# A change to a kernel

A Trainium2 kernel in Tile. Each change is traced through the code before it is run; then its result is given, and at the end why.

## The inputs

From the reference program:

~~~python
D_MODEL = 1024
BATCH = 1
SEQ = 1024
DEPTH = 1
SSD_D_INNER = 1024
SSD_HEAD_DIM = 64
SSD_HEADS = SSD_D_INNER // SSD_HEAD_DIM
SSD_GROUPS = 2
SSD_D_STATE = 128
SSD_CONV = 4
SSD_CHUNK = 128
SSD_CONV_DIM = SSD_D_INNER + 2 * SSD_GROUPS * SSD_D_STATE
SSD_NORM_EPS = 1e-5
DA_HEADS = 8
DA_HEAD_DIM = 64
DA_WIDTH = DA_HEADS * 2 * DA_HEAD_DIM
ROPE_THETA = 500000.0
ROPE_DIM = DA_HEAD_DIM // 4
Q_BLOCK = 128
SUBLN_EPS = 1e-5
D_FF = 2816
FFN_CONV = 3
N_BRANCH = 2
NORM_EPS = 1e-6
IN_SPLITS = (
    SSD_D_INNER,
    SSD_D_INNER + SSD_CONV_DIM,
    SSD_D_INNER + SSD_CONV_DIM + SSD_HEADS,
    SSD_D_INNER + SSD_CONV_DIM + SSD_HEADS + DA_WIDTH,
    SSD_D_INNER + SSD_CONV_DIM + SSD_HEADS + 2 * DA_WIDTH,
    SSD_D_INNER + SSD_CONV_DIM + SSD_HEADS + 3 * DA_WIDTH,
)
IN_WIDTH = SSD_D_INNER + SSD_CONV_DIM + SSD_HEADS + 3 * DA_WIDTH + N_BRANCH * D_MODEL
kernel_name = 'hybrid_ssd_diffattn_gated_convffn'
~~~

The reference program's inputs, by name, type and shape:

~~~text
x: float32 [1, 1024, 1024]
c: float32 [1, 1024]
w_ada: float32 [1, 1024, 6144]
b_ada: float32 [1, 6144]
pre_norm1_w: float32 [1, 1024]
w_in: float32 [1, 1024, 7696]
conv_ssd_w: float32 [1, 4, 1536]
conv_ssd_b: float32 [1, 1536]
dt_bias: float32 [1, 16]
a_log: float32 [1, 16]
d_skip: float32 [1, 16]
ssd_norm_w: float32 [1, 1024]
w_ssd_o: float32 [1, 1024, 1024]
lambda_q1: float32 [1, 64]
lambda_k1: float32 [1, 64]
lambda_q2: float32 [1, 64]
lambda_k2: float32 [1, 64]
subln_w: float32 [1, 128]
w_attn_o: float32 [1, 1024, 1024]
w_out: float32 [1, 1024, 1024]
post_norm1_w: float32 [1, 1024]
pre_norm2_w: float32 [1, 1024]
w_up: float32 [1, 1024, 5632]
conv_ffn_w: float32 [1, 3, 5632]
conv_ffn_b: float32 [1, 5632]
w_down: float32 [1, 2816, 1024]
post_norm2_w: float32 [1, 1024]
~~~

## The kernel

This version passes the check below. Parts that the changes do not touch are left out, as marked.

~~~python
import math
from collections import deque
from contextlib import ExitStack
import numpy as np
import concourse.bass as bass
import concourse.tile as tile
from concourse import mybir
from concourse._compat import with_exitstack
F32 = mybir.dt.float32
F32R = mybir.dt.float32r
AF = mybir.ActivationFunctionType
ALU = mybir.AluOpType
AX = mybir.AxisListType
P = 128
D = 1024
S = 1024
HALF = 512
KD = D // P
NH = 16
# ... lines 20 to 22 left out
LAM_INIT = 0.8 - 0.6 * math.exp(-0.3 * 0)
NEG = -1.0e30
V_B1S, V_B1C, V_PN1, V_CW, V_CB, V_SUB, V_FW, V_FB = 0, 8, 16, 24, 72, 84, 85, 217
# ... lines 26 to 32 stand in the diff
        self.free_list = list(range(n))
        self.of = {}
    def get(self, name, dtype=F32, shape=(P, D)):
        k = self.free_list.pop(0)
        t = self.pool.tile(list(shape), dtype, tag=f"s{k}", name=name, bufs=1)
        self.of[id(t)] = (k, t)
        return t
# ... lines 40 to 45 left out
    def put(self, *tiles):
# ... lines 47 to 64 stand in the diff
        return pmm.tile([P, 2, HALF], F32, tag="mm", name=name, bufs=2)
    def ps_wa(name):
        return pp.tile([P, HALF], F32, tag="wa", name=name, bufs=2)
    def ps_wb(name):
        return pp.tile([P, HALF], F32, tag="wb", name=name, bufs=1)
    def ps_wc(name):
        return pp.tile([P, HALF], F32, tag="wc", name=name, bufs=1)
    def split(hi, lo, raw):
        A.activation(hi, raw, AF.Copy)
        V.tensor_tensor(lo, raw, hi.bitcast(F32), op=ALU.subtract)
    def load_block(ap, name):
        raw = wp.tile([P, KD, P], F32, tag="wraw", name=f"{name}_raw", bufs=3)
        SP.dma_start(raw.rearrange("p k c -> p (k c)"), ap)
        hi = wp.tile([P, KD, P], F32R, tag="whi", name=f"{name}_hi", bufs=4)
        lo = wp.tile([P, KD, P], F32R, tag="wlo", name=f"{name}_lo", bufs=4)
        split(hi, lo, raw)
        return hi, lo
    def load_moving(src, k0, nk, c0, w, name):
        raw = wp.tile([P, nk, w], F32, tag="wraw", name=f"{name}_raw", bufs=3)
        SP.dma_start(raw, src[k0 * P : (k0 + nk) * P, c0 : c0 + w].rearrange("(k p) c -> p k c", p=P))
        hi = wp.tile([P, nk, w], F32R, tag="whi", name=f"{name}_hi", bufs=4)
        lo = wp.tile([P, nk, w], F32R, tag="wlo", name=f"{name}_lo", bufs=4)
# ... lines 87 to 90 left out
        for i, ((lh, ll), (rh, rl)) in enumerate(pairs):
# ... lines 92 to 98 left out
    def dump(name, ap):
        if dbg is not None and name in dbg:
            SP.dma_start(dbg[name], ap)
    xts = [SL.get(f"xt{i}") for i in range(8)]
# ... lines 103 to 117 stand in the diff
        G.tensor_tensor(dst, dst, nhalf[:, : dst.shape[-1]], op=ALU.pow)
    scl = const("scl", [P, KD])
    A.activation(scl, cT, AF.Silu)
    hT = [[new_hl(f"hT{k}_{h}") for h in range(2)] for k in range(KD)]
    ss1 = const("ss1", [P, 8])
    rs1 = const("rs1", [P, 8])
    diag = SL.get("diag", F32, (P, 8, P))
    crow = SL.get("crow")
    adat = [[SL.get(f"ada{s}{n}") for n in "ac"] for s in range(3)]
    rrow = SL.get("rrow", F32, (P, 2, HALF))
    raw3 = SL.get("wf3_raw", F32, (P, KD, P))
    KH = KD // 2
# ... lines 130 to 142 left out
        A.activation(junk_a, xts[i], AF.Square, accum_out=ss1[:, i : i + 1])
    def dot(out, in0, in1, junk, first=0.0):
        V.tensor_tensor_reduce(out=junk, in0=in0, in1=in1, scale=1.0, scalar=first, op0=ALU.mult, op1=ALU.add, accum_out=out)
# ... lines 146 to 170 left out
    def high_h(k, half, src=None):
        xh, hi = xh_of(k, half), hT[k][half][:, 0, :]
# ... lines 173 to 181 left out
    raw0 = [wp.tile([P, KD, P], F32, tag="wraw", name=f"wf{b}_raw", bufs=3) for b in range(3)] + [raw3]
    w0 = [[wp.tile([P, KD, P], F32R, tag=f"w{n}", name=f"wf{b}_{n}", bufs=4) for n in ("hi", "lo")] for b in range(NF)]
# ... lines 184 to 194 left out
    def products(k, half, blocks=range(NF)):
# ... lines 196 to 203 left out
        for _ in range(n):
# ... lines 205 to 207 left out
        gw[j] = wp.tile([P, KD, P], F32, tag="wraw", name=f"wgs{j}_raw", bufs=3)
        SP.dma_start(gw[j].rearrange("p k c -> p (k c)"), a["w_gate"][j])
    def gate_split(j, own=False):
# ... lines 211 to 213 left out
            hi, lo = [wp.tile([P, KD, P], F32R, tag=f"w{n}", name=f"wgs{j}_{n}", bufs=4) for n in ("hi", "lo")]
# ... lines 215 to 217 left out
    def pair_sum(n, k):
# ... lines 219 to 225 left out
        else:
            V.scalar_tensor_tensor(part(r21, k), part(r21, k), col(k + KH), part(r22, k), op0=ALU.add, op1=ALU.subtract)
    order = (("b11", "X"), ("b21", "Z"), ("t2", "X"), ("t1", "Y"), ("t3", "X"), ("b22", "Y"), ("t4", "X"))
    pairs = [("gs", 4, 5), ("rope", 0, 0), ("gs", 6, 7), ("rope", 1, 1), ("gs", 8, 9), ("qk", 2, 2), ("gs", 10, 11)]
    pairs += [("qk", 3, 3), ("gs", 12, 13), ("gs", 14, 15)] + [("xbc", b, b + 1) for b in range(2, 12, 2)]
    HX = {"b11": [hT[k][0] for k in range(KH)], "b21": [hT[k + KH][0] for k in range(KH)], "b22": [hT[k + KH][1] for k in range(KH)]}
# ... lines 232 to 239 stand in the diff
    gsd = [dp.tile([P, S], F32, tag=f"gsd{j}", name=f"gsd{j}") for j in range(8)]
    gad = [dp.tile([P, S], F32, tag=f"gad{j}", name=f"gad{j}") for j in range(8)]
    msd = [dp.tile([P, S], F32, tag=f"msd{j}", name=f"msd{j}") for j in range(8)]
    atd = [dp.tile([P, S], F32, tag=f"atd{j}", name=f"atd{j}") for j in range(8)]
    x1d = [dp.tile([P, D], F32, tag=f"x1d{i}", name=f"x1d{i}") for i in range(8)]
# ... lines 245 to 251 stand in the diff
    kld = dp.tile([2, 64, 8, S], F32, tag="kld", name="kld")
    acd = dp.tile([1, 8, NH, P], F32, tag="acd", name="acd")
    rowd = [dp.tile([1, D], F32, tag=f"rowd{i}", name=f"rowd{i}") for i in range(2)]
    xcd = dp.tile([P, 8, KD, P], F32, tag="xcd", name="xcd")
    h12d = [dp.tile([P, S], F32, tag=f"h12d{k}", name=f"h12d{k}") for k in range(KH)]
    def store_qk(kind, b, hi, lo, tok=slice(0, S)):
        hi, lo = [t if t is None else t.bitcast(F32) for t in (hi, lo)]
# ... lines 259 to 265 left out
        while r < P:
            m, d0 = divmod((b - 2) * P + r, 48)
            n = min(48 - d0, P - r)
            pieces.append((m, 16 + d0, r, n))
            r += n
        for m, d0, r, n in pieces:
            for src, dst, dd in ((hi, qd, 0), (lo, qd, 64)) if kind == "w_q" else ((hi, khd, 0), (lo, kld, 0)):
                SP.dma_start(dst[m // 8, dd + d0 : dd + d0 + n, m % 8, tok], src[r : r + n, :])
    def gate_out(ps, half, dst, vev):
# ... lines 275 to 298 stand in the diff
    def x_load():
# ... lines 300 to 303 left out
        src = {"gs": ("w_gate", "w_gate"), "xbc": ("w_xbc", "w_xbc"), "qk": ("w_q", "w_k"), "rope": ("w_q", "w_k")}[kind]["fv".index(n)]
        t = xw[n, m] = wp.tile([P, 2, KH, P], F32, tag="wraw", name=f"xw{n}{m}", bufs=3)
# ... lines 306 to 316 left out
        t = xhl[m, p] = wp.tile([P, 2, KH, P], F32R, tag=("whi", "wlo")[i % 2], name=f"xw{m}_{order[p][0]}", bufs=4)
# ... lines 318 to 322 left out
        (a11, a12), (a21, a22) = [[xw[n, m][:, h] for h in range(2)] for n in "fv"]
        (s2, s1), (s3, s4) = [[t[:, h] for h in range(2)] for t in sab]
        o, x_, y_, op = ((s1, a21, a22, ALU.add), (s2, s1, a11, ALU.subtract), (s3, a11, a21, ALU.subtract), (s4, a12, s2, ALU.subtract))[i]
        V.tensor_tensor(o, x_, y_, op=op)
# ... lines 327 to 333 left out
        n, bk = order[p]
        o, t = xbank[m][bk], xhl[m, p]
        first = p in (0, 1, 3)
# ... lines 337 to 342 left out
    n_ada, n_ald = 0, 0
    adac = const("adac", [P, 4 * KD])
    gcol = const("gcol", [P, 2 * KD])
# ... lines 346 to 356 left out
        src = ada_of.pop(n_ada)
# ... lines 358 to 421 left out
    def gate_half(j, half):
        ps = ps_wa(f"gs{j}_{half}")
        block_half(ps, gw[j], hT, half)
        return ps
    def hi_of(n, k, src):
# ... lines 427 to 460 stand in the diff
        load_x(3)
# ... lines 462 to 548 left out
        for n, (k, half) in enumerate(units):
# ... lines 550 to 583 left out
            if n == 6:
                for j in range(KH):
# ... lines 586 to 594 stand in the diff
        cgv = [None, [SL.get(f"xc{n}1") for n in "gv"]]
        pair_sum("t2", 3)
        pg = gate_half(2, 0)
        gate_out(pg0[1], 1, gsd[0], vev)
        hi_of("t2", 3, r22)
        lo_of("t2", 1, r22)
# ... lines 601 to 605 left out
        for half in range(2):
# ... lines 607 to 647 left out
        evs_x = [SL.get(f"xevs{i}", F32, (P, 2, HALF)) for i in range(2)]
        SL.put(*b12)
        cgv[0] = [SL.get(f"xc{n}0") for n in "gv"]
# ... lines 651 to 654 left out
        def ps_x(i, name):
            return pmx.tile([P, HALF], F32, tag=f"x{i}", name=name, bufs=1)
        for m, (kind, *_) in enumerate(pairs):
# ... lines 658 to 663 left out
            for p in range(7):
# ... lines 665 to 692 left out
                    V.tensor_tensor(cv[:, HALF:], bank["X"], ev_[:, 0, :], op=ALU.add)
# ... lines 694 to 696 left out
                    V.tensor_tensor(cg[:, HALF:], bank["Y"], ev_[:, 1, :], op=ALU.add)
# ... lines 698 to 705 left out
                if p in ada_at.get(m, ()):
# ... lines 707 to 709 left out
                    if m == 1 and p == 6:
                        SL.put(*adas)
                        rop.extend(SL.get(n) for n in ("ropc", "rops"))
# ... lines 713 to 727 stand in the diff
                        z_split(0)
                    elif p == 5:
                        z_sum(0, 0)
# ... lines 731 to 747 stand in the diff
        t0 = f(sp0_)
        t1 = sp1_
        x_ = f(dtr)
        A.activation(aexp, rows[:, R_AL : R_AL + NH], AF.Exp)
        V.scalar_tensor_tensor(t0, x_, -1.0, x_, op0=ALU.mult, op1=ALU.min)
# ... lines 753 to 755 left out
        V.tensor_scalar(t1, t0, 2.0, None, op0=ALU.add)
# ... lines 757 to 759 left out
        V.tensor_tensor(t0, t0, t1, op=ALU.mult)
        yield
        V.tensor_tensor(t1, t0, t0, op=ALU.mult)
# ... lines 763 to 771 left out
        V.tensor_tensor(dtf, dtf, t0, op=ALU.mult)
        yield
        V.scalar_tensor_tensor(dtf, x_, 0.0, dtf, op0=ALU.max, op1=ALU.add)
        yield
# ... lines 776 to 782 stand in the diff
        A.activation(f(ea), f(acum), AF.Exp)
        A.activation(f(cd), pa[:, CH : 2 * CH], AF.Exp)
        V.tensor_tensor(f(dte), pa[:, CH : 2 * CH], f(acum), op=ALU.subtract)
        A.activation(f(dte), f(dte), AF.Exp)
# ... lines 787 to 793 stand in the diff
        SP.dma_start(acd[0].rearrange("c h l -> h c l"), at_[:NH, :].rearrange("h (c l) -> h c l", l=P))
        SL.put(at_)
    RH = NH // 2
    def load_decay(u):
        if u < 16:
            c, g = divmod(u, 2)
# ... lines 800 to 806 stand in the diff
        if own is not None:
            hi, lo = own
        else:
            hi = wp.tile([P, 2, HALF], F32R, tag="whi", name=f"wv{vh}_{kp}_hi", bufs=4)
            lo = wp.tile([P, 2, HALF], F32R, tag="wlo", name=f"wv{vh}_{kp}_lo", bufs=4)
        wv[vh, kp] = hi, lo
# ... lines 813 to 818 left out
    dec = None
    def ada_end():
        vcol = lambda v0: vec[:, v0 : v0 + KD]
        V.scalar_tensor_tensor(a2c, a2c, 1.0, vcol(V_PN2), op0=ALU.add, op1=ALU.mult)
# ... lines 823 to 871 stand in the diff
        for _ in range(n):
            next(dec, None)
# ... lines 874 to 876 left out
    def new_b12(ks):
        for k in ks:
# ... lines 879 to 884 stand in the diff
        z_split(3)
# ... lines 886 to 892 stand in the diff
        ada_end()
        z_mms(0, 2)
        z_keep(0, "X", 1)
# ... lines 896 to 899 left out
        z_load("a11", 1)
        z_load("a21", 1)
        z_mms(0, 3)
        z_keep(0, "Y", 0)
        z_split(6)
        z_load("a12", 1)
# ... lines 906 to 984 stand in the diff
    BT, CT = [xbcT[8], xbcT[9]], [xbcT[10], xbcT[11]]
# ... lines 986 to 994 left out
    ssy = const("ssy", [P, 8, 2])
# ... lines 996 to 1002 left out
        for _ in range(min(n, len(bg))):
# ... lines 1004 to 1010 left out
        for vh in range(2):
# ... lines 1012 to 1042 left out
        was[n] = wp.tile([P, 4, QW], F32, tag="wraw", name=f"was{n}", bufs=3)
# ... lines 1044 to 1049 left out
        a11, a21, a22, a12 = (t[:, i, :] for i in range(4))
        V.tensor_tensor(a22, a21, a22, op=ALU.add)
        V.tensor_tensor(a21, a11, a21, op=ALU.subtract)
        V.tensor_tensor(a11, a22, a11, op=ALU.subtract)
        V.tensor_tensor(a12, a12, a11, op=ALU.subtract)
# ... lines 1055 to 1064 left out
    def fill(n):
        for _ in range(n):
            next(stream, None)
# ... lines 1068 to 1110 left out
        py = ps_wb(f"py{c}_{g}")
# ... lines 1112 to 1172 left out
            raws[n] = wp.tile([P, KD, P], F32, tag="wraw", name=f"{kind}{j}_raw", bufs=3)
            SP.dma_start(raws[n].rearrange("p k c -> p (k c)"), a[kind][j])
    def split_later(n):
# ... lines 1176 to 1178 left out
        raw = raws.pop(n)
        hi = wp.tile([P, KD, P], F32R, tag="whi", name=f"{kind}{j}_hi", bufs=4)
        lo = wp.tile([P, KD, P], F32R, tag="wlo", name=f"{kind}{j}_lo", bufs=4)
# ... lines 1182 to 1197 left out
    with tc.manual_schedule(engines={EN.PE, EN.DVE, EN.Activation, EN.SP}):
        chunk_in(0)
        fill(2)
# ... lines 1201 to 1210 stand in the diff
        V.tensor_tensor(nlam, lams[:, 1:2], lams[:, 0:1], op=ALU.subtract)
        V.tensor_scalar(nlam, nlam, -LAM_INIT, None, op0=ALU.add)
        subw = const("subw", [P, 1])
        V.tensor_scalar(subw, vec[:, V_SUB : V_SUB + 1], 1.0 - LAM_INIT, None, op0=ALU.mult)
        load_z(0)
        fill(6)
        for u in range(16):
            nxt = u + 1 < 16
# ... lines 1219 to 1268 left out
    vt = [SL.take(t, f"vt{i}", F32, (P, 8, P)) for i, t in enumerate((M[1], yt[2]))]
    thl = [[SL.get(f"tq{n}{i}", F32R) for n in ("hi", "lo")] for i in range(2)]
    pt_ = [[SL.get(f"p{b}_{s}") for s in range(2)] for b in range(2)]
    mw = SL.get("mw")
    ssum = const("ssum", [P, 2, 2])
    nmx = const("nmx", [P, 2, 2])
# ... lines 1275 to 1280 stand in the diff
            V.scalar_tensor_tensor(lo, ps, qscale[kind], hi.bitcast(F32), op0=ALU.mult, op1=ALU.subtract)
            store_qk(kind, b, hi, lo, slice(half * HALF, (half + 1) * HALF))
            finished.add(("low", kind, b, half))
        lows.append(f_)
# ... lines 1285 to 1293 left out
    def load_yT(k, half):
        SL.put(hT[k][half])
        yT[k][half] = new_hl(f"yT{k}_{half}")
        SP.dma_start(yT[k][half].bitcast(F32), ytd[:, 2 * k : 2 * k + 2, half * HALF : (half + 1) * HALF])
# ... lines 1298 to 1305 left out
    def dense_stream():
        for i, (n, half) in enumerate(units):
# ... lines 1308 to 1323 left out
            for k in range(KD):
# ... lines 1325 to 1327 left out
                T.matmul(ps, w[1][:, k, :], xh_, start=False, stop=(k == KD - 1))
# ... lines 1329 to 1336 stand in the diff
                gated(j, half, ps)
# ... lines 1338 to 1359 left out
    def fill(n):
        for _ in range(n):
            next(stream, None)
    items = [(j, i) for j in range(8) for i in range(8)]
    def masked_min(sc, L, col):
        V.tensor_tensor_reduce(out=sc, in0=sc, in1=mw[:, S - L :], scale=1.0, scalar=3.0e38, op0=ALU.add, op1=ALU.min, accum_out=col)
    def scores(t, behind=None):
        j, i = items[t]
        emitted["scores"] += 1
        qs_, ks_, kl = qst[j % 2], kst[j % 2], klo[j % 2]
# ... lines 1370 to 1377 stand in the diff
            sc = ps_mm(f"sc{j}_{i}")
            for s in range(2):
                mms(sc[:, s, :], s)
            if behind is not None:
                behind()
# ... lines 1383 to 1389 stand in the diff
            behind()
        for s in range(2):
            sc = scs[s]
            masked_min(sc[:, :L], L, nmx[:, bq, s : s + 1])
            if s == 0:
                A.activation(pr[s][:, :L], sc[:, :L], AF.Exp, scale=-1.0, bias=nmx[:, bq, s : s + 1], accum_out=ssum[:, bq, s : s + 1])
        return sc
    def probs(t, sc, n_bg):
        i = items[t][1]
        L, bq = (i + 1) * P, i % 2
        pr = pt_[bq]
# ... lines 1401 to 1412 left out
        for n0 in range(0, L, HALF):
            ksl = slice(n0, min(L, n0 + HALF))
            V.scalar_tensor_tensor(pr[0][:, ksl], pr[1][:, ksl], coef[:, bq : bq + 1], pr[0][:, ksl], op0=ALU.mult, op1=ALU.add)
    def transposes(t, k0):
        j, i = items[t]
        nk = min(4, i + 1 - k0)
# ... lines 1419 to 1425 left out
    def values(t, k0, at, nk):
        j, i = items[t]
        grp, qi = divmod(i, 4)
# ... lines 1429 to 1433 left out
    def norm_o(j, grp):
        po, r0 = po_of[j, grp], rsm[:, grp, :, 0]
        A.copy(ob, po)
        def first():
            V.tensor_tensor(sqt, r0, r0, op=ALU.mult)
            V.tensor_tensor(sqt, sqt, sso, op=ALU.mult)
# ... lines 1440 to 1446 stand in the diff
        bg.extendleft([(("norm", j, grp), second), (None, lambda: None), (None, lambda: None), (None, first), (None, lambda: None), (None, squares)])
    def out_o(j, grp):
        need(("norm", j, grp))
        ptr = ps_wb(f"ot{j}_{grp}")
        for qi in range(4):
            T.transpose(ptr[:, qi * P : (qi + 1) * P], ob[:, qi, :], ident)
# ... lines 1453 to 1455 left out
        A.activation(oe, ptr, AF.Copy, scale=subw)
# ... lines 1457 to 1466 left out
    def a_sum(n, k):
        x_, y_ = [quarter(q, k) for q in minus[n]]
        V.tensor_tensor(quarter(homes[n], k), x_, y_, op=ALU.subtract)
# ... lines 1470 to 1484 left out
        for _ in range(min(n, len(prep))):
# ... lines 1486 to 1494 left out
        t = aw[kind, m] = wp.tile([P, 2, KH, P], F32, tag="wraw", name=f"wao{kind}{m}", bufs=3)
# ... lines 1496 to 1514 left out
        t = ahl[m, p] = wp.tile([P, 2, KH, P], F32R, tag=("whi", "wlo")[n_ahl % 2], name=f"wao{m}_{order[p][0]}", bufs=4)
        n_ahl += 1
        split(t[:, 0], t[:, 1], a_left(m, p))
    def a_mms(m, p, ks=range(KH)):
        n, bk = order[p]
        o, t = abank[m][bk], ahl[m, p]
        first = p in (0, 1, 3)
# ... lines 1522 to 1528 left out
    def gate_in(m, half=0):
# ... lines 1530 to 1533 left out
    def gate_c(j, half, src=None):
# ... lines 1535 to 1550 left out
    with tc.manual_schedule(engines={EN.PE, EN.DVE, EN.Activation, EN.Pool}):
        for n in range(NFIRST - 6):
            fill(1)
            if n == 1:
# ... lines 1555 to 1561 stand in the diff
                turn_y(7, 1, ps_wc)
# ... lines 1563 to 1565 left out
        osb = SL.get("osb", F32, (P, 2, 4, P))
        ob, oe = osb[:, 0], osb[:, 1].rearrange("p q d -> p (q d)")
# ... lines 1568 to 1570 left out
        fill(6)
        pend = None
        for t, (j, i) in enumerate(items):
            quota = (j * sum(share) + sum(share[: i + 1])) * nfill // (8 * sum(share)) - done
            done += quota
# ... lines 1576 to 1601 stand in the diff
                SL.put(*qst[0], *kst[0], *klo[0], vt[0])
                for r in range(2):
                    r_get(r, 0)
# ... lines 1605 to 1611 stand in the diff
                pend = (j, i // 4)
            elif i % 4 == 2:
                pend = None
        SL.put(*pt_[0], *qst[1], *kst[1], *klo[1], *pt_[1], vt[1], *aTs, mw)
# ... lines 1616 to 1697 left out
            V.tensor_tensor(mraw[2 * m + 1][:, H1], abank[m]["X"], evq(m, 0), op=ALU.add)
# ... lines 1699 to 1708 left out
            V.tensor_tensor(mraw[2 * m][:, H1], abank[m]["Y"], evq(m, 1), op=ALU.add)
# ... lines 1710 to 1719 left out
            raw = wp.tile([P, 2, HALF], F32, tag="wraw", name=f"wo1_{kp}_raw", bufs=3)
# ... lines 1721 to 1760 left out
                    V.tensor_tensor(mv[:, H1], bank["X"], evq(m, 0), op=ALU.add)
                    aw_split(m + 1, 1)
                else:
                    V.tensor_tensor(mg[:, H1], bank["Y"], evq(m, 1), op=ALU.add)
# ... lines 1765 to 1802 left out
        a11, a12, a21, a22 = ra[:, 0], ra[:, 1], rb[:, 0], rb[:, 1]
        V.tensor_tensor(a22, a21, a22, op=ALU.add)
        V.tensor_tensor(a21, a11, a21, op=ALU.subtract)
        V.tensor_tensor(a11, a22, a11, op=ALU.subtract)
        V.tensor_tensor(a12, a12, a11, op=ALU.subtract)
        for i, (x_, y_) in enumerate(((a11, a22), (a21, a12))):
# ... lines 1809 to 1814 left out
    order = (("b11", "X"), ("b21", "Z"), ("t2", "X"), ("t1", "Y"), ("t3", "X"), ("b22", "Y"), ("t4", "X"))
# ... lines 1816 to 1823 left out
        for _ in range(n):
# ... lines 1825 to 1828 left out
            t = wt[kind, m] = wp.tile([P, 2, KH, P], F32, tag="wraw", name=f"wu{kind}{m}", bufs=3)
# ... lines 1830 to 1855 left out
            t = wp.tile([P, 2, KH, P], F32R, tag=("whi", "wlo")[i % 2], name=name, bufs=4)
# ... lines 1857 to 1867 left out
        (a11, a12), (a21, a22) = [[wt[n, m][:, h] for h in range(2)] for n in "fv"]
# ... lines 1869 to 1988 left out
    with tc.manual_schedule(engines={EN.PE, EN.DVE, EN.Activation, EN.Pool}):
# ... lines 1990 to 2198 left out
        def left_part(p, kp):
# ... lines 2200 to 2202 left out
            nk = min(2, KF - 2 * kp)
# ... lines 2204 to 2209 left out
            src = gld[n] if n[0] == "a" else gld["s12" if n in ("s1", "s2") else "s34"][:, :, 1 - int(n[1]) % 2, :]
            SP.dma_start(st[:, :nk], src[:, 2 * kp : 2 * kp + nk, :])
            split(hi[:, :nk], lo[:, :nk], st[:, :nk])
        def right_part(p, kp):
            n = downs[p][1]
            nk = min(2, KF - 2 * kp)
            if n[0] == "b":
# ... lines 2217 to 2225 stand in the diff
            return hi, lo
        def down_mms(p, kp, q):
            rn, bk = downs[p][1:]
            more = rn in ("t2", "t3", "t4", "b22")
            o = dbank[bk][q]
# ... lines 2231 to 2238 left out
        wd = {}
# ... lines 2240 to 2382 left out
def host_arrays(i):
# ... lines 2384 to 2389 left out
    z, xbc, dtc, q, k, v, gates = np.split(w_in, [1024, 2560, 2576, 3600, 4624, 5648], axis=1)
# ... lines 2391 to 2398 left out
    rows = np.concatenate([f("dt_bias"), f("a_log"), f("d_skip"), f("lambda_q1"), f("lambda_k1"), f("lambda_q2"), f("lambda_k2")])[None]
# ... lines 2400 to 2405 left out
    return {
        "x": np.ascontiguousarray(i["x"])[0],
        "cT": np.ascontiguousarray(np.ascontiguousarray(i["c"])[0].reshape(8, 128).T),
        "w_ada": np.ascontiguousarray(f("w_ada")[:, 2048:].reshape(1024, 4, 8, 128).transpose(1, 2, 3, 0)),
        "w_ada1": np.ascontiguousarray(f("w_ada")[:, :2048].reshape(1024, 2, 8, 128).transpose(2, 1, 3, 0)),
        "xT": np.ascontiguousarray(np.ascontiguousarray(i["x"])[0].T).reshape(8, 128, 1024),
        "vec": np.ascontiguousarray(vec),
# ... lines 2413 to 2419 stand in the diff
        "w_gate": blocks(gates),
# ... lines 2421 to 2442 left out
~~~

## The check

Each version is built for the chip and then run in the instruction-level simulator with its race detector on. The run must end, and the outputs must be finite and agree with the reference within bounds. A version can fail by a data race, a semaphore race, a deadlock, NaN or inf, wrong values, a read of memory that it has not written, or a refusal by the build. The simulator fills memory that was never written with NaN and refuses most reads of bytes that still belong to an earlier tile. Tile gives a tile its slot at its first write; tiles of one tag take their slots in the order in which the code first writes them, while other ready work may be reordered; a deadlock over slots is found when the kernel is built. The race detector takes semaphore waits and drains, with what follows from them, as order. Queue order serves between TensorE's matmuls and transposes, except in the row-tile case below; on another engine it does not order a compute instruction's write after an earlier compute instruction's read, whatever the distance. It also counts as data races, when nothing orders them, two engines on one PSUM bank and 32-partition quadrant, reads included; two matmuls from different row tiles of one tiling mode into one bank and quadrant; and two Pool instructions in which different Q7 cores both read or both write the same 16 partitions, the cores being counted from each operand's start partition. A wait on an engine's compute instruction covers its earlier compute instructions. Most reads of SBUF or PSUM bytes last written under another tensor's name are refused, padding included.

## Change 1, to the kernel above

~~~diff
--- before.py
+++ after.py
@@ -26,7 +26,7 @@
 V_BA, V_PN2, V_PO1, V_PO2 = 261, 293, 301, 309
 NVEC = 317
 R_DTB, R_AL, R_DS, R_LAM = 0, 16, 32, 48
-NROW = 48 + 256
+NROW = 48
 class Slots:
     def __init__(self, pool, n):
         self.pool = pool
@@ -47,18 +47,27 @@
         for t in tiles:
             k, _ = self.of.pop(id(t))
             self.free_list.append(k)
+class Ring:
+    def __init__(self, pool):
+        self.pool = pool
+    def tile(self, shape, dtype, **kw):
+        n = math.prod(shape[1:])
+        t = self.pool.tile([P, D + 64], dtype, **kw)[:, :n]
+        return t.rearrange("p (a b) -> p a b", b=shape[2]) if len(shape) == 3 else t.rearrange("p (a b c) -> p a b c", b=shape[2], c=shape[3])
 @with_exitstack
 def kernel_body(ctx: ExitStack, tc: tile.TileContext, a: dict, out: bass.AP, dbg=None):
     nc = tc.nc
     V, A, G, T, SP = nc.vector, nc.scalar, nc.gpsimd, nc.tensor, nc.sync
+    cq = ctx.enter_context(tc.tile_pool(name="cq", bufs=1))
+    wp = Ring(ctx.enter_context(tc.tile_pool(name="wp", bufs=1)))
+    sp = ctx.enter_context(tc.tile_pool(name="sp", bufs=1))
     cp = ctx.enter_context(tc.tile_pool(name="cp", bufs=1))
-    wp = ctx.enter_context(tc.tile_pool(name="wp", bufs=1))
-    sp = ctx.enter_context(tc.tile_pool(name="sp", bufs=1))
     pp = ctx.enter_context(tc.tile_pool(name="pp", bufs=1, space=bass.MemoryType.PSUM))
     dp = ctx.enter_context(tc.tile_pool(name="dp", bufs=1, space=bass.MemoryType.DRAM))
     SL = Slots(sp, NSLOT)
     def const(name, shape, dtype=F32):
-        return cp.tile(shape, dtype, tag=name, name=name)
+        pool = cq if name in ("cT", "nhalf", "aexp", "ident", "adac", "gcol", "ssy") else cp
+        return pool.tile(shape, dtype, tag=name, name=name)
     pairs_of_banks = ExitStack()
     pmm = pairs_of_banks.enter_context(tc.tile_pool(name="pmm", bufs=1, space=bass.MemoryType.PSUM))
     def ps_mm(name):
@@ -103,15 +112,16 @@
     def load_x(i):
         SP.dma_start(xts[i], a["x"][i * P : (i + 1) * P, :])
     cT = const("cT", [P, KD])
+    nhalf = const("nhalf", [P, 8])
+    aexp = const("aexp", [P, NH])
+    ident = const("ident", [P, P])
+    ones = const("ones", [P, P])
     SP.dma_start(cT, a["cT"])
     load_x(0)
-    ident = const("ident", [P, P])
     SP.dma_start(ident, a["ident"])
     load_x(1)
     vec = const("vec", [P, NVEC])
-    ones = const("ones", [P, P])
     V.memset(ones, 1.0)
-    nhalf = const("nhalf", [P, 8])
     V.memset(nhalf, -0.5)
     def rstd_of(dst, ss, mean_scale, eps):
         V.tensor_scalar(dst, ss, mean_scale, eps, op0=ALU.mult, op1=ALU.add)
@@ -232,8 +242,6 @@
     b12 = [hT[k][1] for k in range(KH)]
     qscale = {"w_q": -0.125, "w_k": 1.0}
     rows = const("rows", [P, NROW])
-    tri = const("tri", [P, P])
-    maskbig = const("maskbig", [P, P])
     zdh = [dp.tile([P, 4, D], F32, tag=f"zd{h}", name=f"zd{h}") for h in range(2)]
     vd = [dp.tile([P, D], F32, tag=f"vd{i}", name=f"vd{i}") for i in range(8)]
     ytd = dp.tile([P, 2 * KD, S], F32, tag="ytd", name="ytd")
@@ -245,7 +253,7 @@
     KF = NFF // 2
     gld = {n: dp.tile([P, KF, HALF], F32, tag=f"gld_{n}", name=f"gld_{n}") for n in ("a11", "a12", "a22")}
     gld |= {n: dp.tile([P, KF, 2, HALF], F32, tag=f"gld_{n}", name=f"gld_{n}") for n in ("s12", "s34")}
-    wtd = [dp.tile([P, KF, 2, HALF], F32, tag=f"wtd_{i}", name=f"wtd_{i}") for i in range(2)]
+    wtd = [dp.tile([P, KF, HALF], F32, tag="wtd_0", name="wtd_0"), dp.tile([P, KF, 2, HALF], F32, tag="wtd_1", name="wtd_1")]
     wsa = [[dp.tile([P, 2, HALF], F32, tag=f"wsa{m}_{i}", name=f"wsa{m}_{i}") for i in range(2)] for m in range(4)]
     qd = dp.tile([2, P, 8, S], F32, tag="qd", name="qd")
     khd = dp.tile([2, 64, 8, S], F32, tag="khd", name="khd")
@@ -275,24 +283,40 @@
         e = vev[:, half, :]
         A.activation(e, ps, AF.Tanh, scale=0.5)
         SP.dma_start(dst[:, half * HALF : (half + 1) * HALF], e)
-    ZW = (D + NH) // 4
+    ZW = (264, 256)
     zleft, zop = {}, {}
     def z_load(n, g):
-        kh, h = int(n[2]) - 1, int(n[1]) - 1
-        c0 = 2 * ZW * h + ZW * g
-        t = zxr.rearrange("p (k c) -> p k c", c=ZW) if n == "a22" else wp.tile([P, KH, ZW], F32, tag="wraw", name=f"wz{n}{g}", bufs=3)
-        SP.dma_start(t, a["w_zdt"][kh * HALF : (kh + 1) * HALF, c0 : c0 + ZW].rearrange("(k p) c -> p k c", p=P))
+        kh, h, w = int(n[2]) - 1, int(n[1]) - 1, ZW[g]
+        c0 = 2 * ZW[0] * g + w * h
+        src = a["w_zdt"][kh * HALF : (kh + 1) * HALF, c0 : c0 + w].rearrange("(k p) c -> p k c", p=P)
+        if n == "a22":
+            t = [z22[i][:, :, :w] for i in range(2)]
+            for i in range(2):
+                SP.dma_start(t[i], src[:, 2 * i : 2 * i + 2, :])
+        else:
+            whole = wp.tile([P, KH, w], F32, tag="wraw", name=f"wz{n}{g}", bufs=3)
+            SP.dma_start(whole, src)
+            t = [whole]
         zleft[n, g] = t
     def z_sum(i, g):
         a11, a12, a21, a22 = (zleft[n, g] for n in ("a11", "a12", "a21", "a22"))
         o, x_, y_, op = ((a21, a21, a22, ALU.add), (a11, a21, a11, ALU.subtract), (a21, a22, a11, ALU.subtract), (a12, a12, a11, ALU.subtract))[i]
-        V.tensor_tensor(o, x_, y_, op=op)
+        if i % 2:
+            V.tensor_tensor(o[0], x_[0], y_[0], op=op)
+            return
+        for h in range(2):
+            ks = slice(2 * h, 2 * h + 2)
+            piece = lambda t: t[h] if len(t) == 2 else t[0][:, ks]
+            V.tensor_tensor(piece(o), piece(x_), piece(y_), op=op)
     def z_split(i):
         g, p = divmod(i, 7)
-        n = order[p][0]
-        hi = wp.tile([P, KH, ZW], F32R, tag="whi", name=f"wz{g}{n}_hi", bufs=4)
-        lo = wp.tile([P, KH, ZW], F32R, tag="wlo", name=f"wz{g}{n}_lo", bufs=4)
-        split(hi, lo, zleft[("a11", "a12", "a11", "a21", "a21", "a12", "a22")[p], g])
+        n, w = order[p][0], ZW[g]
+        hi = wp.tile([P, KH, w], F32R, tag="whi", name=f"wz{g}{n}_hi", bufs=4)
+        lo = wp.tile([P, KH, w], F32R, tag="wlo", name=f"wz{g}{n}_lo", bufs=4)
+        src = zleft[("a11", "a12", "a11", "a21", "a21", "a12", "a22")[p], g]
+        for h, t in enumerate(src):
+            ks = slice(KH // len(src) * h, KH // len(src) * (h + 1))
+            split(hi[:, ks], lo[:, ks], t)
         zop[i] = hi, lo
     xw, xhl, xbank = {}, {}, {}
     x_loads = [(n, m) for m in range(len(pairs)) for n in "fv"]
@@ -427,34 +451,33 @@
         A.activation(HX[n][k][:, 0, :], part(src, k), AF.Copy)
     def lo_of(n, k, src):
         V.tensor_tensor(HX[n][k][:, 1, :], part(src, k), HX[n][k][:, 0, :].bitcast(F32), op=ALU.subtract)
-    wdr = []
-    wset = lambda k: wdr[1] if k == 9 else wdr[0]
+    wdr = [None] * 2
+    dn_set = {0: 0, 1: 0} | {k: k % 2 for k in range(2, 7)} | {7: 0, 8: 0, 9: 1, 10: 0}
+    def new_wdr(i, name):
+        wdr[i] = [SL.get(f"{name}{j}", F32, (P, 2, HALF)) for j in range(2)]
     def down_load(k, i):
         r0 = (k + KF * i) * P
-        SP.dma_start(wset(k)[i].rearrange("p h c -> p (h c)"), a["w_down"][r0 : r0 + P, :])
-    def down_sum(k, i):
-        (b11, b12), (b21, b22) = [(t[:, 0, :], t[:, 1, :]) for t in wset(k)]
-        o, x_, y_ = ((b11, b12, b11), (b12, b22, b12), (b22, b22, b11), (b21, b21, b22))[i]
-        V.tensor_tensor(o, x_, y_, op=ALU.subtract)
-        if i % 2 == 1:
-            SP.dma_start(wtd[i // 2][:, k, :, :], wset(k)[i // 2])
-    n_dn, n_dl = 0, 0
-    dn_loads = [(k, i) for k in (0, 1, 2, 3, 4, 5, 6, 7, 8, 10) for i in range(2)]
+        SP.dma_start(wdr[dn_set[k]][i].rearrange("p h c -> p (h c)"), a["w_down"][r0 : r0 + P, :])
+    n_dn = 0
     def down(what):
-        nonlocal n_dn, n_dl
+        nonlocal n_dn
         for x_ in what:
-            if x_ == "s":
-                down_sum(*divmod(n_dn, 4))
-                n_dn += 1
-            else:
-                down_load(*dn_loads[n_dl])
-                n_dl += 1
-    down_at = {(2, 4): "l", (2, 6): "l", (3, 2): "s", (3, 3): "s", (3, 4): "s", (3, 5): "l", (3, 6): "s", (4, 0): "l", (4, 1): "s", (4, 2): "s", (4, 3): "s"}
-    down_at |= {(4, 4): "ls", (4, 5): "l", (4, 6): "s", (5, 0): "s", (5, 2): "s", (5, 4): "s"}
-    down_at |= {(9, 4): "l", (9, 5): "l", (10, 2): "s", (10, 3): "s", (10, 4): "s", (10, 5): "ls", (10, 6): "l"}
-    for m in (11, 12, 13):
-        down_at |= {(m, 1): "s", (m, 2): "s", (m, 3): "s", (m, 4): "ls", (m, 5): "l"}
-    down_at |= {(14, 1): "s", (14, 2): "s"}
+            if isinstance(x_, tuple):
+                down_load(*x_)
+                continue
+            k, i = divmod(n_dn, 3)
+            n_dn += 1
+            (b11, b12), (b21, b22) = [(t[:, 0, :], t[:, 1, :]) for t in wdr[dn_set[k]]]
+            o, x_, y_ = ((b11, b12, b11), (b22, b22, b11), (b21, b21, b22))[i]
+            V.tensor_tensor(o, x_, y_, op=ALU.subtract)
+            if i == 0:
+                SP.dma_start(wtd[0][:, k], b11)
+            elif i == 2:
+                SP.dma_start(wtd[1][:, k], wdr[dn_set[k]][1])
+    down_at = {(2, 4): [(0, 0)], (2, 6): [(0, 1)], (3, 2): "s", (3, 3): "s", (3, 4): "s", (3, 5): [(1, 0)], (4, 0): [(1, 1)], (4, 2): "s", (4, 4): "s", (4, 6): "s"}
+    down_at |= {(9, 4): [(2, 0)], (9, 5): [(2, 1)], (10, 3): ["s", (3, 0)], (10, 4): ["s", (3, 1)], (10, 6): ["s", (4, 0)]}
+    for m in range(11, 15):
+        down_at |= {(m, 0): ["s"] + [(m - 7, 1)] * (m > 10 and m < 14), (m, 3): "s", (m, 6): ["s"] + [(m - 6, 0)] * (m < 13)}
     EN = mybir.EngineType
     with tc.manual_schedule(engines={EN.PE, EN.DVE, EN.Activation, EN.SP}):
         load_x(2)
@@ -586,9 +609,7 @@
                     SP.dma_start(h12d[j], b12[j].rearrange("p h t -> p (h t)").bitcast(F32))
             if n == 9:
                 x_load()
-        SP.dma_start(rows, a["rows"].broadcast_to([P, NROW]))
-        SP.dma_start(tri, a["tri"])
-        SP.dma_start(maskbig, a["maskbig"])
+        SP.dma_start(rows, a["rows"][:, :NROW].broadcast_to([P, NROW]))
         x_load()
         SL.put(diag, *[t for p_ in adat for t in p_], rrow, raw3, *xT.values())
         vev1 = SL.get("vev1", F32, (P, 2, HALF))
@@ -713,15 +734,15 @@
                         swt.extend(SL.get(f"sw{n}") for n in range(2))
                         SP.dma_start(rop[0], a["ropc"])
                         SP.dma_start(rop[1], a["rops"])
-                if (m, p) in ((2, 4), (9, 4)):
-                    wdr[:] = [[SL.get(f"wdr0{j}", F32, (P, 2, HALF)) for j in range(2)]]
+                if (m, p) in ((2, 4), (9, 4), (10, 3)):
+                    new_wdr(int(m == 10), f"wdr{m}")
                 down(down_at.get((m, p), ""))
-                if (m, p) == (5, 6):
-                    SL.put(*wdr[0])
+                if (m, p) in ((5, 1), (14, 2)):
+                    SL.put(*wdr[int(m == 14)])
                 if last:
                     if p == 3:
                         SL.put(*sab)
-                        zxr = SL.get("zxr", F32, (P, KH * ZW))
+                        z22 = [SL.get(f"z22{i}", F32, (P, 2, HALF)) for i in range(2)]
                     for n in {1: ("a11",), 2: ("a21",), 3: ("a12", "a22")}.get(p, ()):
                         z_load(n, 0)
                     if p == 4:
@@ -731,17 +752,17 @@
                         z_split(1)
         m = len(pairs) - 1
         A.copy(cgv[m % 2][1][:, :HALF], xbank[m]["X"])
-        SL.put(*evs_x, *cgv[(m - 1) % 2])
-    zev = [SL.get(f"zev{i}", F32, (P, 4, ZW)) for i in range(2)]
-    zout = [SL.get(f"zout{i}", F32, (P, 4, ZW)) for i in range(2)]
+        SL.put(*evs_x, *cgv[(m - 1) % 2], *wdr[0])
+    zev = [[SL.get(f"zev{i}{j}", F32, (P, 2, ZW[0])) for j in range(2)] for i in range(2)]
     sm1 = SL.get("sm1", F32, (P, 8, 8, NH))
     sm2 = SL.get("sm2", F32, (P, 1024))
     dtr, dt, la, acum, ea, cd, dte, sp0_ = (sm1[:, n] for n in range(8))
     sp1_ = sm2[:, 256:384]
     cbm = sm2[:, 384:640].rearrange("p (g l) -> p g l", g=2)
     btok = sm2[:, 640:896].rearrange("p (g l) -> p g l", g=2)
-    growt = sm2[:, :P]
-    aexp = const("aexp", [P, NH])
+    growt = cbm[:, 0]
+    tri = sm2[:, 896:1024]
+    lamr = sm2[:, :256]
     CH = 8 * NH
     f = lambda t: t.rearrange("p c h -> p (c h)")
     def decays_a():
@@ -776,7 +797,7 @@
         V.scalar_tensor_tensor(la, dt, -1.0, aexp[:, None, :].broadcast_to([P, 8, NH]), op0=ALU.mult, op1=ALU.mult)
         yield
     def decays_b():
-        pa = ps_x(1, "acum_ps")
+        pa = ps_x(0, "acum_ps")
         T.matmul(pa[:, :CH], tri, f(la), start=True, stop=True)
         T.matmul(pa[:, CH : 2 * CH], ones, f(la), start=True, stop=True)
         V.tensor_copy(f(acum), pa[:, :CH])
@@ -787,7 +808,7 @@
     def decays_c():
         at_ = SL.get("acs")
         for half in range(2):
-            pt = ps_x((3, 1)[half], f"acT_ps{half}")
+            pt = ps_x(2 + half, f"acT_ps{half}")
             for q in range(4):
                 T.transpose(pt[:NH, q * P : (q + 1) * P], acum[:, 4 * half + q, :], ident)
             V.tensor_copy(at_[:NH, half * HALF : (half + 1) * HALF], pt[:NH, :])
@@ -800,7 +821,7 @@
             SP.dma_start(M[u % 3], acd[:, c, g * RH : (g + 1) * RH, :].broadcast_to([P, RH, P]))
     wv = {}
     def fetch_v(vh, kp):
-        raw = zxr[:, :D].rearrange("p (k c) -> p k c", c=HALF) if (vh, kp) == (0, 3) else wp.tile([P, 2, HALF], F32, tag="wraw", name=f"wv{vh}_{kp}_raw", bufs=3)
+        raw = z22[0] if (vh, kp) == (0, 3) else wp.tile([P, 2, HALF], F32, tag="wraw", name=f"wv{vh}_{kp}_raw", bufs=3)
         SP.dma_start(raw, a["w_v"][2 * kp * P : (2 * kp + 2) * P, vh * HALF : (vh + 1) * HALF].rearrange("(k p) c -> p k c", p=P))
         return raw
     def split_v(vh, kp, raw, own=None):
@@ -823,49 +844,53 @@
         V.scalar_tensor_tensor(gcol[:, :KD], adac[:, :KD], 0.5, vcol(V_PO1), op0=ALU.mult, op1=ALU.mult)
         V.tensor_tensor(gcol[:, KD:], adac[:, 3 * KD :], vcol(V_PO2), op=ALU.mult)
     def ada_turn():
-        pr = ps_wb("adat")
+        pr = ps_wc("adat")
         T.transpose(pr[: 2 * KD, :P], gcol, ident)
         V.tensor_copy(growt[: 2 * KD, :], pr[: 2 * KD, :P])
         for n in range(2):
             SP.dma_start(rowd[n].rearrange("o (k p) -> (o k) p", p=P), growt[n * KD : (n + 1) * KD, :])
     last_pair = len(pairs) - 1
     zbank = {}
-    def z_banks(g, bk, p, qs=range(4)):
-        own = (lambda q: ps_x((0, 2, 3, 1)[q], f"z{g}{p}_{q}")) if (bk == "X") == (g == 0) else (lambda q: (ps_wa, ps_wa, ps_wb, ps_wc)[q](f"z{g}{p}_{q}"))
-        for q in qs:
-            zbank[g, bk, q] = own(q)[:, :ZW]
-    def z_mms(g, p, qs=range(4)):
+    def z_mms(g, p):
         n, bk = order[p]
         bk = "X" if bk == "X" else "Y"
         first = p in (0, 1, 3)
-        if first:
-            z_banks(g, bk, p, qs)
         wh, wl = zop[7 * g + p]
-        for q in qs:
-            o = zbank[g, bk, q]
+        for q in range(4):
+            if first:
+                name = f"z{g}{p}_{q}"
+                if (bk == "X") == (g == 0):
+                    zbank[g, bk, q] = ps_x((0, 2, 3)[q], name) if q < 3 else ps_wb(name)
+                else:
+                    zbank[g, bk, q] = ps_x(1, name) if q == 2 else (ps_wa, ps_wc, None, ps_wa)[q](name)
+            o = zbank[g, bk, q][:, : ZW[g]]
             tsl = slice(q * P, (q + 1) * P)
             for k in range(KH):
                 xh_, xl_ = HX[n][k][:, 0, tsl], HX[n][k][:, 1, tsl]
                 T.matmul(o, xh_, wh[:, k, :], start=(k == 0 and first), stop=False, skip_group_check=not first)
                 T.matmul(o, xh_, wl[:, k, :], start=False, stop=False, skip_group_check=not first)
                 T.matmul(o, xl_, wh[:, k, :], start=False, stop=(k == KH - 1), skip_group_check=not first)
-    def z_keep(g, bk, e, qs=range(4)):
-        for q in qs:
-            A.copy(zev[e][:, q, :], zbank[g, bk, q])
-    def z_out(g, h, half, bk, e, o):
-        t = zout[o]
+    def z_keep(g, bk, e):
+        w = ZW[g]
+        for q in range(4):
+            A.copy(zev[e][q // 2][:, q % 2, :w], zbank[g, bk, q][:, :w])
+    def z_out(g, h, half, bk, e, plain=False):
+        w = ZW[g]
         lo = NH if g == 0 and h == 0 else 0
-        for q in range(4):
-            if e is None:
-                A.activation(t[:, q, :], zbank[g, bk, q], AF.Silu)
-            else:
-                V.tensor_tensor(t[:, q, :], zbank[g, bk, q], zev[e][:, q, :], op=ALU.add)
-        if lo:
-            V.tensor_tensor(dtr[:, 4 * half : 4 * half + 4, :], t[:, :, :NH], rows[:, None, R_DTB : R_DTB + NH].broadcast_to([P, 4, NH]), op=ALU.add)
-        if e is not None:
-            A.activation(t[:, :, lo:], t[:, :, lo:], AF.Silu)
-        z0 = 2 * ZW * h + ZW * g + lo - NH
-        SP.dma_start(zdh[half][:, :, z0 : z0 + ZW - lo], t[:, :, lo:])
+        z0 = 504 * h + 248 * g
+        for i in range(2):
+            t = zev[e][i]
+            for q in (2 * i, 2 * i + 1):
+                d, src = t[:, q % 2, :w], zbank[g, bk, q][:, :w]
+                if plain:
+                    A.activation(d, src, AF.Silu)
+                else:
+                    V.tensor_tensor(d, src, d, op=ALU.add)
+            if lo:
+                V.tensor_tensor(dtr[:, 4 * half + 2 * i : 4 * half + 2 * i + 2, :], t[:, :, :NH], rows[:, None, R_DTB : R_DTB + NH].broadcast_to([P, 2, NH]), op=ALU.add)
+            if not plain:
+                A.activation(t[:, :, lo:w], t[:, :, lo:w], AF.Silu)
+            SP.dma_start(zdh[half][:, 2 * i : 2 * i + 2, z0 : z0 + w - lo], t[:, :, lo:w])
     def run_decays(n):
         nonlocal dec
         dec = dec or decays_a()
@@ -879,6 +904,8 @@
             hT[k][1] = new_hl(f"b12_{k}")
             SP.dma_start(hT[k][1].rearrange("p h t -> p (h t)").bitcast(F32), h12d[k])
     with tc.manual_schedule(engines={EN.PE, EN.DVE, EN.Activation, EN.SP}):
+        SP.dma_start(tri, a["tri"])
+        SP.dma_start(lamr, a["rows"][:, R_LAM : R_LAM + 256].broadcast_to([P, 256]))
         z_mms(0, 0)
         z_sum(1, 0)
         z_split(2)
@@ -886,7 +913,7 @@
         z_keep(0, "X", 0)
         posts(0)
         z_mms(0, 1)
-        z_out(0, 0, 0, "Y", 0, 0)
+        z_out(0, 0, 0, "Y", 0)
         z_sum(2, 0)
         z_split(4)
         posts(1)
@@ -906,79 +933,76 @@
         z_load("a22", 1)
         posts(5, 6, 7)
         SL.put(*cgv[last_pair % 2])
-        down("ss")
+        new_wdr(0, "wdrz")
+        down([(7, 0), (7, 1)])
         z_mms(0, 4)
-        z_out(0, 1, 1, "X", 0, 1)
+        z_out(0, 1, 1, "X", 0)
         z_split(7)
-        down("ll")
         z_mms(0, 5)
-        z_out(0, 0, 1, "Y", 1, 0)
+        z_out(0, 0, 1, "Y", 1)
         z_split(8)
         z_sum(0, 1)
         down("s")
         z_mms(0, 6)
-        z_out(0, 1, 0, "X", None, 1)
+        z_out(0, 1, 0, "X", 0, True)
         z_sum(1, 1)
         z_split(9)
-        run_decays(10)
+        run_decays(12)
+        down(["s", (8, 0)])
         z_mms(1, 0)
-        z_keep(1, "X", 0)
+        z_keep(1, "X", 1)
         z_split(10)
         z_sum(3, 1)
         v_raw.append(fetch_v(0, 0))
-        run_decays(11)
+        run_decays(12)
+        assert next(dec, None) is None
+        down("s")
         z_mms(1, 1)
-        z_out(1, 0, 0, "Y", 0, 0)
-        run_decays(5)
+        z_out(1, 0, 0, "Y", 1)
+        decays_b()
         z_sum(2, 1)
         z_split(11)
+        down([(8, 1)])
         v_raw.append(fetch_v(0, 1))
         z_mms(1, 2)
-        z_keep(1, "X", 1)
-        assert next(dec, None) is None
-        decays_b()
+        z_keep(1, "X", 0)
+        decays_c()
         z_split(12)
         SL.put(*HX["t2"])
-        wdr.append([SL.get(f"wdr1{j}", F32, (P, 2, HALF)) for j in range(2)])
-        down_load(9, 0)
-        down("sss")
+        new_wdr(1, "wdry")
+        down([(9, 0), (9, 1), "s", "s"])
         v_raw.append(fetch_v(0, 2))
-        z_mms(1, 3, (0, 1))
-        decays_c()
-        z_mms(1, 4, (0, 1))
-        z_keep(1, "Y", 0, (0, 1))
-        z_mms(1, 3, (2, 3))
-        z_keep(1, "Y", 0, (2, 3))
+        z_mms(1, 3)
+        z_keep(1, "Y", 1)
         z_split(13)
         v_raw.append(fetch_v(0, 3))
         SL.put(*HX["t1"])
         xch = [SL.get(f"xch{i}", F32, (P, KD, P)) for i in range(2)]
         zown = [SL.get(f"zown{n}", F32R, (P, 2, HALF)) for n in range(2)]
-        M = [SL.get(f"M{n}", F32, (P, NH // 2, P)) for n in range(3)]
+        M = [SL.get(f"M{n}", F32, (P, RH, P)) for n in range(3)]
         SP.dma_start(xch[0], xcd[:, 0])
-        down_load(9, 1)
-        down("ll")
-        z_mms(1, 4, (2, 3))
-        z_out(1, 1, 1, "X", 0, 1)
+        down(["s", (10, 0)])
+        z_mms(1, 4)
+        z_out(1, 1, 1, "X", 1)
         split_v(0, 0, v_raw.pop(0), zown)
-        down("ss")
+        down(["s", "s", (10, 1)])
         SL.put(*HX["t3"])
         for n in range(3):
             load_decay(n)
         SP.dma_start(xch[1], xcd[:, 1])
         z_mms(1, 5)
-        z_out(1, 0, 1, "Y", 1, 0)
+        z_out(1, 0, 1, "Y", 0)
         split_v(0, 1, v_raw.pop(0))
         split_v(0, 2, v_raw.pop(0))
         down("ss")
         new_b12((0, 1))
         z_mms(1, 6)
-        z_out(1, 1, 0, "X", None, 1)
+        z_out(1, 1, 0, "X", 1, True)
         split_v(0, 3, v_raw.pop(0))
-        down("ssss")
+        down("ss")
         new_b12((2, 3))
-    assert n_ada == 32 and n_dn == 4 * KF
-    SL.put(*HX["t4"], *zev, *zout, zxr, *wdr[0], *wdr[1])
+    assert n_ada == 32 and n_dn == 3 * KF
+    SL.put(*HX["t4"], *zev[0], *zev[1], *z22, *wdr[0], *wdr[1])
     singles.close()
     pairs_of_banks = ExitStack()
     pmm = pairs_of_banks.enter_context(tc.tile_pool(name="pmm2", bufs=1, space=bass.MemoryType.PSUM))
@@ -1201,10 +1225,10 @@
         chunk_decay(0)
         chunk_mask(0, 0)
         chunk_mask(0, 1)
-        lamt = sm2[:, :P].rearrange("p (a d) -> p a d", d=64)
+        rl = lamr.rearrange("p (a b d) -> p a b d", a=2, b=2)
+        lamt = rl[:, :, 0, :]
         lams = const("lams", [P, 2])
         nlam = const("nlam", [P, 1])
-        rl = rows[:, R_LAM : R_LAM + 256].rearrange("p (a b d) -> p a b d", a=2, b=2)
         V.tensor_tensor(lamt, rl[:, :, 0, :], rl[:, :, 1, :], op=ALU.mult)
         V.reduce_sum(lams, lamt, axis=AX.X)
         A.activation(lams, lams, AF.Exp)
@@ -1275,6 +1299,7 @@
     rsm = const("rsm", [P, 2, 4, 2])
     coef = const("coef", [P, 2])
     sso = const("sso", [P, 4])
+    sqj = const("sqj", [P, P])
     sqt = const("sqt", [P, 4])
     def low_part(kind, b, half, ps, hi, lo):
         def f_():
@@ -1329,8 +1354,8 @@
                 r = (8 * (i - 12) + k) % 32
                 if 12 <= i < 16 and r % 4 == 3:
                     load_yT(r // 4, 0)
-                elif 16 <= i < 19 and r % 3 == 2:
-                    load_yT(r // 3, 1)
+                elif 16 <= i < 18 and r % 2 == 1:
+                    load_yT(r // 2, 1)
                 if k < KD - 1:
                     yield
             if kind == "w_ssd_o":
@@ -1370,8 +1395,8 @@
         L, bq, tsl = (i + 1) * P, i % 2, slice(i * P, (i + 1) * P)
         pr = pt_[bq]
         def mms(sc, s):
-            for n0 in range(0, L, HALF):
-                n1 = min(L, n0 + HALF)
+            cuts = [0, 2 * P, L] if L == HALF + P else [*range(0, L, HALF), L]
+            for n0, n1 in zip(cuts, cuts[1:]):
                 T.matmul(sc[:, n0:n1], qs_[s][:, tsl], ks_[s][:, n0:n1], start=True, stop=False)
                 T.matmul(sc[:, n0:n1], qs_[s][:, tsl], kl[s][:, n0:n1], start=False, stop=True)
         if L <= HALF:
@@ -1383,7 +1408,8 @@
             for s in range(2):
                 masked_min(sc[:, s, :L], L, nmx[:, bq, s : s + 1])
             return sc
-        scs = [ps_mm(f"sc{j}_{i}_{s}").rearrange("p h t -> p (h t)") for s in range(2)]
+        lead = 2 * P if L == HALF + P else 0
+        scs = [ps_mm(f"sc{j}_{i}_{s}").rearrange("p h t -> p (h t)")[:, lead:] for s in range(2)]
         for s in range(2):
             mms(scs[s], s)
         if behind is not None:
@@ -1440,7 +1466,7 @@
             rstd_of(sqt, sqt, 1.0 / P, 1e-5)
         def squares():
             for qi in range(4):
-                A.activation(osb[:, 1, qi, :], ob[:, qi, :], AF.Square, accum_out=sso[:, qi : qi + 1])
+                A.activation(sqj, ob[:, qi, :], AF.Square, accum_out=sso[:, qi : qi + 1])
         def second():
             V.tensor_tensor(sqt, sqt, r0, op=ALU.mult)
             V.tensor_tensor(ob, ob, sqt[:, :, None].broadcast_to([P, 4, P]), op=ALU.mult)
@@ -1555,7 +1581,7 @@
                 turn_y(6, 1, ps_wc)
                 load_heads(0)
                 V.memset(mw[:, : S - P], 0.0)
-                V.tensor_copy(mw[:, S - P :], maskbig)
+                SP.dma_start(mw[:, S - P :], a["maskbig"])
             elif n == 8:
                 turn_y(7, 0)
             elif n == 9:
@@ -1576,26 +1602,29 @@
             f1 = (quota + 1) // 2
             nxt = t + 1 < len(items)
             x = {}
+            early = {0: 1, 1: 1, 2: 1, 3: 2, 4: 2, 7: 2}.get(i, 0) if nxt else 0
             def first_turn():
+                fill(1 if early else 0 if nxt else 2)
                 x[0] = transposes(t, 0)
             if nxt:
                 sc = scores(t + 1, first_turn)
             else:
                 first_turn()
-            fill(f1)
             f2 = (quota - f1 + 1) // 2
+            fill(f1 - (early == 1))
             if i >= 4:
                 x[4] = transposes(t, 4)
             if nxt:
                 probs(t + 1, sc, 2)
             run_bg(1)
             values(t, 0, *x[0])
-            fill(f2)
+            f3 = quota - f1 - f2
+            fill(f2 - (early == 2) + (f3 if i == 6 else 0))
             if i % 4 == 2 and pend is not None:
                 out_o(*pend)
             if i >= 4:
                 values(t, 4, *x[4])
-            fill(quota - f1 - f2)
+            fill(0 if i == 6 else f3)
             run_bg(1)
             emitted["values"] += 1
             if t == 55:
@@ -1605,7 +1634,7 @@
                 r_get(1, KH - 1, False)
             elif 56 < t < 63:
                 prepare(1)
-            if j < 7 and i == (4 if j == 0 else 3):
+            if j < 7 and i == (3 if j == 0 else 2):
                 load_heads(j + 1)
             if i % 4 == 3:
                 norm_o(j, i // 4)
@@ -2217,9 +2246,16 @@
                 r, c = int(n[1]) - 1, int(n[2]) - 1
                 return load_moving(a["w_down"], r * KF + 2 * kp, nk, c * HALF, HALF, f"wd{n}_{kp}")
             raw = wp.tile([P, 2, HALF], F32, tag="wraw", name=f"wd{n}_{kp}_raw", bufs=3)
-            i = int(n[1]) - 1
-            r, c = ((0, 0), (1, 1), (0, 1), (1, 0))[i]
-            SP.dma_start(raw[:, :nk], wtd[r][:, 2 * kp : 2 * kp + nk, c, :])
+            if n == "t3":
+                top = wp.tile([P, 2, HALF], F32, tag="wraw", name=f"wd{n}_{kp}_top", bufs=3)
+                for r, t in enumerate((top, raw)):
+                    r0 = (r * KF + 2 * kp) * P
+                    SP.dma_start(t[:, :nk], a["w_down"][r0 : r0 + nk * P, HALF:].rearrange("(k p) c -> p k c", p=P))
+                V.tensor_tensor(raw[:, :nk], raw[:, :nk], top[:, :nk], op=ALU.subtract)
+            elif n == "t1":
+                SP.dma_start(raw[:, :nk], wtd[0][:, 2 * kp : 2 * kp + nk, :])
+            else:
+                SP.dma_start(raw[:, :nk], wtd[1][:, 2 * kp : 2 * kp + nk, int(n == "t2"), :])
             hi = wp.tile([P, 2, HALF], F32R, tag="whi", name=f"wd{n}_{kp}_hi", bufs=4)
             lo = wp.tile([P, 2, HALF], F32R, tag="wlo", name=f"wd{n}_{kp}_lo", bufs=4)
             split(hi[:, :nk], lo[:, :nk], raw[:, :nk])
@@ -2413,7 +2449,7 @@
         "rows": rows,
         "snw": f("ssd_norm_w")[None],
         "w_xbc": blocks(xbc),
-        "w_zdt": np.ascontiguousarray(np.concatenate([dtc, z], axis=1)),
+        "w_zdt": np.ascontiguousarray(np.concatenate([dtc, z[:, :248], z[:, 504:768], z[:, 248:504], z[:, 768:]], axis=1)),
         "w_q": blocks(q[:, rot_first]),
         "w_k": blocks(k[:, rot_first]),
         "w_v": np.ascontiguousarray(v),
~~~

### Trace

1. The hunks, in order.
- `NROW` falls from 304 to 48. `Ring` makes every `wp` tile a slice of [P, 1088]. Pools `cq` and `cp` divide the constants.
- `nhalf`, `aexp`, `ident` and `ones` are named earlier. `tri` and `maskbig` lose their own constants.
- `wtd[0]` shrinks to one half per k.
- The z blocks become 264 and 256 wide. `z_load`, `z_sum` and `z_split` handle an a22 made of two slots.
- `down_sum` goes from four steps to three, on two sets of `wdr`. `down_at` is rewritten.
- `tri` and `lamr` become slices of `sm2`, and `growt` becomes `cbm[:, 0]`.
- The PSUM tags of `decays_b`, `decays_c`, `ada_turn` and `z_mms` change.
- `zout` disappears, so `z_out` works in place in `zev` and takes a new column formula, `z0`.
- `lamt` is computed in place. `sqj` is added, and so are `cuts`/`lead` in the scores, different fills, and `t3` formed on load.
- The host reorders the columns of `w_zdt`.

2. `Ring`. The largest z block is 4*264 = 1056 elements, and 4*256 = 1024 for the second group. The usual blocks are 8*128 = 1024. All are within 1088. Three-dimensional and four-dimensional shapes both get a rearrange, and no printed `wp.tile` has another rank. The operands stay inside the written part, so the extra 32 or 64 elements are not read.

3. Left-operand loads. `c0 = 2 * ZW[0] * g + w * h` gives 0 and 264 for g=0, then 528 and 528+256 = 784 for g=1. The last ends at 1040, the width of `w_zdt`. On the host the pieces are dtc (16), z[0:248], z[504:768], z[248:504], z[768:1024], with widths 16+248 = 264, 264, 256, 256. So block (g,h) holds these z columns:
- (0,0) holds 0..248.
- (0,1) holds 504..768.
- (1,0) holds 248..504.
- (1,1) holds 768..1024.

4. Output columns. Does `z0 = 504 * h + 248 * g` put them back? The store is `SP.dma_start(zdh[half][:, 2 * i : 2 * i + 2, z0 : z0 + w - lo], t[:, :, lo:w])`.
- (0,0): z0 = 0, width 264-16 = 248, columns 0..248. Right.
- (0,1): z0 = 504, width 264, columns 504..768. Right.
- (1,0): z0 = 248, width 256, columns 248..504. Right.
- (1,1): z0 = 504+248 = 752, width 256, columns 752..1008. The block holds z[768:1024].

So the last block lands 16 columns too low. It overwrites 752..768, which (0,1) had written, and columns 1008..1024 of both `zdh` tiles get no write from any `z_out`. The removed formula is a control on the arithmetic: `2 * ZW * h + ZW * g + lo - NH` with ZW=260 gave 764 for (1,1), with width 260, ending at 1024. The new one falls 16 short because the second group's step is 248 for h=0 but 264 for h=1.

5. Does another line write 1008..1024? `zdh` is a DRAM tile [P, 4, D]. The printed writer is `z_out` alone. It is called with (g,h,half) covering all eight combinations, (1,1,1) after `z_mms(1, 4)` and (1,1,0) after `z_mms(1, 6)`. Both use 752. The reader, `load_z`, is in left-out lines, but the gate z needs all 1024 inner channels, so a read that stops at 1008 would not serve the kernel. The bytes belong to one tile per half, so no earlier name supplies them.

6. `z_out` in place. Is a value in `zev` lost that a later step needs? For g=0 the order is keep X→0, out Y with 0, keep X→1, keep Y→0, out X with 0, out Y with 1, plain in 0. Each kept value has one consumer before its slot is rewritten. For g=1 the indices are exchanged throughout, with the same property. `dtr` receives rows 4*half+2*i and the next, from `t[:, :, :NH]`, only for (0,0), which both halves call.

7. PSUM for z. With g=1, X takes wa, wc, x1, wa and Y takes x0, x2, x3, wb. `decays_b` takes x0 after `z_out(1, 0, 0, "Y", 1)`, the last reader of the p=1 banks. `decays_c` takes x2 and x3 before `z_mms(1, 3)` opens Y again. No held bank is asked for. The position of `ada_turn` is left out.

8. `run_decays`. There are 12+12 steps and then one `next` in the assert. Earlier it was 26 and one. The generator's yields return None, so the assert would accept an unfinished generator. Some yields are left out, so whether 25 steps reach the end cannot be counted.

9. `down`. The steps are 6 for k=0,1, then 15 for k=2..6 (m=10..14), then 12 for k=7..10, in all 33 = 3*11, as the assert asks. Load (4,0) at (10,6) follows k=2's third step. Load (5,0) at (11,6) follows k=3's last. At (14,2) set 1 is put, after k=5 ended at (13,6), while k=6 uses set 0 until (14,6). Load (8,0) follows k=7's second step, the last that reads `wdr[0][0]`. The algebra holds: t1 = b12-b11, t2 = b22-t1, and b21-t2 as before. t3 = b22-b12 is formed as bottom minus top.

10. `sm2`. `lamr` is 0..256, `sp1_` 256..384, `cbm` 384..640, `btok` 640..896, `tri` 896..1024. They are disjoint. `tri` is loaded at the top of the block, before `decays_b`. `lamt` overwrites exactly the elements that it reads as in0, and `rl` is not read again in the printed lines.

11. Scores with L=640: `lead` is 256, so sc[0:256] occupies 256..512 of the first bank and sc[256:640] occupies 0..384 of the second. Each matmul stays in one bank. `mw` now receives `maskbig` by DMA, legal into SBUF. The slot sum and the pool total cannot be formed from the printed lines.

12. Weighing. Steps 6, 7, 9, 10 and 11 hold, and step 8 stays open. Step 4 is certain on every schedule: 16 columns of each `zdh` half are never written, and 256 columns are displaced. The first effect met is the load of z over columns 1008..1024, a read of memory that was never written. Those bytes hold the NaN fill, and if they happened to be finite the displaced columns would still give wrong values. The forecast is failure by the unwritten read, with NaN as the nearest alternative label.

Verdict before the run: it reads memory that it has not written, or goes out of bounds (chance of passing: 4 in 100).

### Result

The version produced NaN or inf.

~~~text
NonfiniteError: zd0_152 has 2048 nan elements, 1.5625%
~~~

## Trying a fix

Step 4 found this fault. The message's 2048 NaN elements are 128 partitions times the 16 columns of 1008..1024, and 1.5625% is 16/1024. The line `z0 = 504 * h + 248 * g` must give 768 for (1,1); no other printed line repeats the slip.

~~~diff
--- before.py
+++ after.py
@@ -878,5 +878,5 @@
         w = ZW[g]
         lo = NH if g == 0 and h == 0 else 0
-        z0 = 504 * h + 248 * g
+        z0 = 504 * h + (ZW[0] if h else ZW[0] - NH) * g
         for i in range(2):
             t = zev[e][i]
~~~

The four stores now start at 0, 504, 248 and 768 with widths 248, 264, 256 and 256, so they cover 0..1024 once and no column is displaced. The patch adds no tile and no instruction. The remaining risk lies in what the NaN hid: the unfinished generator of step 8, the split score banks, and the `t3` formed on load. None shows a fault in the printed lines, so a pass is likely. Chance of passing: 82 in 100.

The patched version passed the check.

The run bears out the new column offset: the four stores cover 0 to 1024 once and the outputs agree within bounds, though the patched version was not run on a chip. The patch cures the fault, adds no order and gives up no part of the change. That the NaN elements are columns 1008 to 1024 fits the arithmetic, but rests on the left-out `load_z`. The 2048 elements are 1.5625% of 128 times 1024, so the message counts one of the four slices of that `zdh` tile. The patched version differs in the one line for `z0`, so the pass ties the NaN to that line. The try calls the generator of step 8 unfinished; step 8 only left its length open.

## Why change 1 failed

The column at which a block is stored must follow from the order of the columns on the host. Before the change all blocks were 260 wide and the z columns kept their natural order, so `2 * ZW * h + ZW * g + lo - NH` placed every block. The step for g depended on h already then, 244 for h=0 and 260 for h=1, because the 16 dt columns stand in block (0,0) alone; the term `lo - NH` accounted for them. The new formula drops that term and uses 248 = 264 - 16 as the step for both h, where h=1 needs 264. A chip would be harmed too (not run): the displaced 256 columns are wrong whatever the unwritten 16 hold.

The trace in hindsight. The forecast found the true cause: step 4 decided it.

One weak point is in step 12, "The forecast is failure by the unwritten read, with NaN as the nearest alternative label": the run reported NaN elements and no refused read. The deciding steps 3 and 4 hold.

Step 5 rested on the left-out `load_z`; the message fits its conclusion. Step 8 left the length of `decays_a` open, and step 11 the space sum; the patched version keeps both unchanged and passed, so neither fails the check.

To carry over. When block widths, the order of the columns or a store offset changes, compute the store range of every block, the last included. Check that each is the range of the columns that the block holds, and that together they cover all that is read later.
